# A change to a kernel

A Trainium2 kernel in raw Bass. Each change is traced through the code before it is run; then its result is given, and at the end why.

## The inputs

From the reference program:

~~~python
D_MODEL = 1024
BATCH = 1
SEQ = 1024
DEPTH = 2
CHUNK = 64
N_META = 16
Q_BLOCK = 128
A_HEADS = 4
A_DH = 64
A_DV = 2 * A_DH
A_QK = A_HEADS * 2 * A_DH
A_W = A_HEADS * A_DV
B_HEADS = 8
B_DH = 64
B_W = B_HEADS * B_DH
EVEN_W = A_W + B_W
EVEN_SPLITS = (A_QK, A_QK, A_W, A_W, B_W, B_W, B_W, B_W)
EVEN_IN = 2 * A_QK + 2 * A_W + 4 * B_W
C_HEADS = 8
C_NOPE = 128
C_ROPE = 64
C_DV = 128
C_QK = C_NOPE + C_ROPE
Q_LORA = 512
KV_LORA = 256
C_W = C_HEADS * C_DV
ODD_SPLITS = (Q_LORA, KV_LORA, C_ROPE, C_W)
ODD_IN = Q_LORA + KV_LORA + C_ROPE + C_W
ROPE_THETA = 10000.0
LN_EPS = 1e-5
RMS_EPS = 1e-6
ALPHA = (2.0 * DEPTH) ** 0.25
BETA = (8.0 * DEPTH) ** -0.25
N_EVEN = (DEPTH + 1) // 2
N_ODD = DEPTH // 2
kernel_name = "hybrid_diff_stickbreak_mla_streaming"
_drawn_inputs = setup_inputs
def setup_inputs(seed: int = 0) -> dict:
    key = jax.random.key(seed)
    k = jax.random.split(key, 18)
    n = jax.random.normal
    f32 = jnp.float32
    return {
        "x": n(k[0], (BATCH, SEQ, D_MODEL), f32),
        "meta": n(k[1], (N_META, D_MODEL), f32),
        "ln_g": 1.0 + 0.02 * n(k[2], (DEPTH, D_MODEL), f32),
        "ln_b": 0.02 * n(k[3], (DEPTH, D_MODEL), f32),
        "ev_w_in": n(k[4], (N_EVEN, D_MODEL, EVEN_IN), f32) * D_MODEL ** -0.5,
        "ev_w_out": n(k[5], (N_EVEN, EVEN_W, D_MODEL), f32) * (EVEN_W ** -0.5 * BETA),
        "ev_lam_q1": 0.1 * n(k[6], (N_EVEN, A_DH), f32),
        "ev_lam_k1": 0.1 * n(k[7], (N_EVEN, A_DH), f32),
        "ev_lam_q2": 0.1 * n(k[8], (N_EVEN, A_DH), f32),
        "ev_lam_k2": 0.1 * n(k[9], (N_EVEN, A_DH), f32),
        "ev_subln": 1.0 + 0.02 * n(k[10], (N_EVEN, A_DV), f32),
        "od_w_in": n(k[11], (N_ODD, D_MODEL, ODD_IN), f32) * D_MODEL ** -0.5,
        "od_q_norm": 1.0 + 0.02 * n(k[12], (N_ODD, Q_LORA), f32),
        "od_w_uq": n(k[13], (N_ODD, Q_LORA, C_HEADS * C_QK), f32) * Q_LORA ** -0.5,
        "od_kv_norm": 1.0 + 0.02 * n(k[14], (N_ODD, KV_LORA), f32),
        "od_w_ukv": n(k[15], (N_ODD, KV_LORA, C_HEADS * (C_NOPE + C_DV)), f32) * KV_LORA ** -0.5,
        "od_w_out": n(k[16], (N_ODD, C_W, D_MODEL), f32) * (C_W ** -0.5 * BETA),
    }
def setup_inputs(seed=0):
    import zlib
    import numpy as np
    out = dict(_drawn_inputs(seed))
    spreads = {}
    factors = {'meta': 4.227,
     'ev_lam_q1': 64.0,
     'ev_lam_k1': 6.28,
     'ev_lam_q2': 4.479,
     'ev_lam_k2': 8.0,
     'ev_subln': 8.0,
     'od_q_norm': 8.0,
     'od_w_uq': 2.98,
     'od_kv_norm': 8.0}
    for name, (base, spread) in spreads.items():
        noise = np.random.default_rng([zlib.crc32(name.encode()), seed]).standard_normal(out[name].shape)
        drawn = base * np.exp(spread * noise) if base else spread * noise
        out[name] = jnp.asarray(drawn.astype(out[name].dtype))
    for name, factor in factors.items():
        out[name] = (out[name] * factor).astype(out[name].dtype)
    return out
~~~

## The kernel

This version passes the check below. Parts that the changes do not touch are left out, as marked.

~~~python
import concourse.bass as bass
from concourse import mybir
from collections import namedtuple
from contextlib import ExitStack
import math
import numpy as np
# ... lines 7 to 13 stand in the diff
META, SEQ, D = 16, 1024, 1024
TOK = META + SEQ
KD = D // 128
CHUNK = 64
CHUNKS = [(0, 352), (352, 344), (696, 344)]
X_PIECES = [(k0, 2, *CHUNKS[0]) for k0 in (0, 2, 4, 6)]
X_PIECES += [(k0, 4, *chunk) for chunk in CHUNKS[1:] for k0 in (0, 4)]
NB = SEQ // 128
A_UNITS, B_UNITS, HEADS = 4, 4, 8
UNITS = A_UNITS + B_UNITS
X_FIRST = {(k0, c0): n for n, (k0, _, c0, _) in enumerate(X_PIECES)}
DH = 64
SCALE64 = DH ** -0.5
# ... lines 27 to 32 left out
MASKED = -1.0e30
# ... lines 34 to 36 left out
META_Q = NB
def keys_of(i):
    return META if i == META_Q else META + 128 * (i + 1)
# ... lines 40 to 46 left out
def query_cols(i):
    return (0, META) if i == META_Q else (META + 128 * i, 128)
def proj_cols(s):
    c0, w = CHUNKS[s[3]]
    return (META, w - META) if s[1] in ("g1", "qn", "qr") and s[3] == 0 else (c0, w)
def turns_of(blocks):
    if blocks == [META_Q]:
# ... lines 54 to 56 left out
def group_of(layer, b):
    blocks = [META_Q] if b == META_Q else [b // 2 * 2, b // 2 * 2 + 1]
# ... lines 59 to 63 left out
LAT_NORM_AT = {s: n for n, s in enumerate(LAT_NORMS)}
NO_HI = ("v0", "vn", "cq", "ckv")
KT_OF = {"q0": KD, "k0": KD, "v0": KD, "g0": KD, "cq": KD, "ckv": KD, "kpe": KD, "g1": KD,
# ... lines 67 to 71 left out
def make_groups():
    groups, tsteps = [], []
    pairs = [[2 * j, 2 * j + 1] for j in range(NB // 2)]
    for u in range(A_UNITS):
        groups += [(0, "A", u, 0, b) for b in [[META_Q]] + pairs]
    for u in range(A_UNITS, UNITS):
        groups += [(0, "B", u, m, b) for b in [[META_Q]] + pairs for m in range(2)]
    for u in range(HEADS):
        groups += [(1, "C", u, 0, b) for b in pairs]
    for g, group in enumerate(groups):
        tsteps += [(g, i, slot) for slot, i in enumerate(group[4])]
    return groups, tsteps
GROUPS, TSTEPS = make_groups()
GROUP_STEPS = {g: [t for t in range(len(TSTEPS)) if TSTEPS[t][0] == g] for g in range(len(GROUPS))}
P_OWNER = ["pool" if GROUPS[g][1] == "C" else "dve"
           for g, i, slot in TSTEPS]
FIRST_B = min(t for t in range(len(TSTEPS)) if GROUPS[TSTEPS[t][0]][1] == "B")
def kind_of(t):
    return GROUPS[TSTEPS[t][0]][1]
def unit_groups(layer, u):
    return [g for g in range(len(GROUPS)) if GROUPS[g][0] == layer and GROUPS[g][2] == u]
def chunk_of(i):
    q0, _ = query_cols(i)
    return next(c for c, (c0, w) in enumerate(CHUNKS) if q0 + 128 <= c0 + w)
# ... lines 96 to 98 left out
def queries(u, chunks):
    qn = proj("qn", u)[chunks]
    return between(proj("qr", u)[chunks], qn) if u % 2 == 0 else qn
def before_attention(layer):
    if layer == 0:
        return proj("k0", 0) + proj("v0", 0)[:2] + proj("q0", 0)[:1] + proj("v0", 0)[2:]
# ... lines 105 to 113 left out
    for n, gate in enumerate(gates):
# ... lines 115 to 127 left out
    assert not left and not due
    return out + proj("kn", 0)
def in_attention(layer):
    if layer == 0:
        out = proj("q0", 0)[1:]
        for u in range(UNITS):
            k, v, q = (proj(kind, u + 1) if u + 1 < UNITS else [] for kind in ("k0", "v0", "q0"))
# ... lines 135 to 145 left out
O_STEPS = [("O", 0, b) for b in [META_Q] + list(range(NB))] + [("O", 1, b) for b in range(NB)]
O_AT = {s: n for n, s in enumerate(O_STEPS)}
WEIGHTS = TILES[0] + [("y", n) for n in range(NB + 1)] + TILES[1] + [("y", n) for n in range(NB + 1, 2 * NB + 1)]
WEIGHT_AT = {s: n for n, s in enumerate(WEIGHTS)}
# ... lines 150 to 153 left out
FILLS = [O_STEPS[:2], O_STEPS[NB + 1:NB + 1 + 2]]
# ... lines 155 to 158 left out
class Lines:
# ... lines 160 to 165 left out
    def put(self, engine, line, step, ns, after=(), tail=0, table=None):
        self.lines.setdefault((engine, line), []).append((step, ns, [k for k in after if k], tail, table))
# ... lines 168 to 177 left out
    def run(self):
        while True:
            best = None
            for engine in RANK:
                heads = []
                for rank, line in enumerate(RANK[engine]):
# ... lines 184 to 205 left out
        assert not any(self.lines.values())
# ... lines 207 to 211 left out
def weave(layer):
# ... lines 213 to 223 left out
    def freed(s):
        return ("dve", s) if kind_of(s[1]) == "A" else ("act", s) if kind_of(s[1]) == "B" else ("act", ("E", s[1], 0))
    def made(t):
        return P_OWNER[t], ("C", t)
# ... lines 228 to 233 left out
    for n, s in enumerate(s_steps):
        _, t, m, c = s
        g, i, slot = TSTEPS[t]
        _, kind, u, head, _ = GROUPS[g]
        chunks = score_chunks(i)
        w = chunks[c][1]
        after = [freed(s_steps[n - len(banks)])] if n >= len(banks) else []
        if m == 0 and c == 0 and head == 0:
            cq = chunk_of(i)
# ... lines 243 to 249 stand in the diff
        else:
            L.put("dve", "S", s, 1.06 * w + 150 * (kind == "A") + 70,
                  [("pe", s)] + [made(t - 2)] * (kind == "A" and m == 0 and c == 0 and t - 2 >= t0)
                  + [made(t - 4)] * (kind == "C" and c == 0 and t - 4 >= t0), 90)
        if c == len(chunks) - 1 and kind != "B":
            L.put("dve", "M", ("M", t, m), 210 if c else 90, [("dve", s)], 90)
            n_all = keys_of(i)
            if kind == "A":
                L.put("act", "E", ("E", t, m), 0.85 * n_all + 380, [("dve", ("M", t, m))], 100, "exp")
            else:
                L.put("act", "E", ("E", t, m), 0.85 * n_all + 350 * len(chunks), [("dve", ("M", t, m)), emptied(g)], 100, "exp")
        if c == len(chunks) - 1 and m == maps_of(kind) - 1:
            n_all = keys_of(i)
            if kind == "A":
                L.put("dve", "C", ("C", t), 1.4 * n_all + 800, [("act", ("E", t, 1)), emptied(g)], 90)
            elif kind == "C":
                L.put("dve", "C", ("C", t), 260, [("act", ("E", t, 0))], 90)
                cut = META + 128 * first_tiles(i) if slot else 0
                if slot:
                    L.put("pool", "C", ("C", t, 0), 0.84 * cut + 184, [("dve", ("C", t))], 70)
                L.put("pool", "C", ("C", t), 0.84 * (n_all - cut) + 184, [("dve", ("C", t))], 70)
            else:
                L.put("dve", "C", ("C", t), 2.45 * n_all + 50, [("act", s), emptied(g)], 90)
    ring, stored = [], []
    for g in groups:
        _, kind, u, head, blocks = GROUPS[g]
        turns = turns_of(blocks)
        for k, tiles in enumerate(turns):
            n, cols = 0, 0
            wide = META if blocks == [META_Q] else 256
            for tile in tiles:
                n += sum(not (i != META_Q and tile > i + 1) for i in blocks)
# ... lines 282 to 284 left out
            if kind == "C":
                full, part = full[:1] + [("pool", ("C", GROUP_STEPS[g][1], 0))], full[1:]
# ... lines 287 to 293 left out
            L.put("pe", "X", x, (2 if kind == "B" else 3) * 0.46 * cols + 20 * n,
# ... lines 295 to 298 left out
        if kind == "B":
# ... lines 300 to 309 left out
        elif kind == "C":
# ... lines 311 to 315 left out
        if kind == "A" and g == unit_groups(0, u)[-1]:
# ... lines 317 to 320 left out
        if kind == "C" and g == unit_groups(1, u)[-1] and u + 1 < HEADS:
# ... lines 322 to 326 left out
        kind, u = WEIGHTS[n]
# ... lines 328 to 342 left out
    for at, k in enumerate(WO_ORDER[layer]):
# ... lines 344 to 363 left out
    first_o = O_STEPS[layer * (NB + 1)]
    turn = {s: n for n, s in enumerate(within)}
    for s in within:
        _, kind, u, c = s
        c0, w = CHUNKS[c]
        before = [read(within[turn[s] - 2])] if turn[s] >= 2 else []
# ... lines 370 to 373 left out
        else:
            if c == 0:
                ready = [("pool", ("W", WEIGHT_AT[kind, u]))] if WEIGHT_AT[kind, u] >= first_split else []
            if kind in ("k0", "kn") and u >= 2:
# ... lines 378 to 386 left out
        a, d = {"k0": (700, 870), "q0": (700, 870), "g0": (360, 440), "g1": (360, 440), "rms0": (0, 580),
                "kn": (360, 440), "qn": (360, 440), "qr": (1450, 2700)}.get(kind, (0, 440))
        if kind not in NO_HI:
# ... lines 390 to 407 left out
        if kind in ("q0", "qr"):
            L.put("pool", "Q", s, 1400, [("dve", s)], 70)
        if kind in ("v0", "vn") and c == 2:
# ... lines 411 to 423 left out
    for n, o in enumerate(FILLS[layer]):
# ... lines 425 to 434 left out
def make_orders():
# ... lines 436 to 450 left out
    for layer in range(2):
# ... lines 452 to 454 left out
        else:
            for s in O_STEPS[:NB + 1]:
                every(("OA", *s[1:]), "dve")
                every(s, *[e for e in order if e != "pe" or s not in FILLS[0]])
            for n, s in enumerate(BEFORE[1]):
                if n == 3:
                    every(("OT", 0))
                projected(s)
            every(("L", 0), "sp")
        for engine, steps in weave(layer).run().items():
            order[engine] += steps
    for s in O_STEPS[NB + 1:]:
        if s not in FILLS[1]:
            every(("OA", *s[1:]), "dve")
# ... lines 469 to 474 stand in the diff
N_CONSTS = 7
SLOT = {s: n % 2 for n, s in enumerate(STATIONARY)}
TURN_BEFORE, TURN_BANK = {}, {}
_bank_turns = {}
for _s in PROJ:
    TURN_BANK[_s] = PTURN[_s] % 2
    TURN_BEFORE[_s] = _bank_turns.get(TURN_BANK[_s])
# ... lines 482 to 495 left out
for _s in ORDER["pe"]:
    if _s[0] == "S":
        S_CHUNK[_s[1:]] = len(S_OWNER)
        S_OWNER.append("dve" if kind_of(_s[1]) == "A" else "act")
# ... lines 500 to 502 left out
for _s in ORDER["act"]:
    if _s[0] == "E":
        if kind_of(_s[1]) == "A":
            MAPS_DONE[_s[1:]] = len(MAPS_DONE) + 1
        STATS_DONE[_s[1:]] = len(STATS_DONE) + 1
S_BANK, S_BEFORE, _had = [], [], {}
for _s in ORDER["pe"]:
    if _s[0] == "S":
        _layer = GROUPS[TSTEPS[_s[1]][0]][0]
        _b = SCORE_BANKS[_layer][len(S_BANK) % len(SCORE_BANKS[_layer])]
        S_BEFORE.append(_had.get(_b))
        _had[_b] = len(S_BANK)
        S_BANK.append(_b)
T_TURN, RING, _t, _r = {}, {}, 0, 0
_waiting = []
for _s in ORDER["pe"]:
# ... lines 519 to 537 left out
B_GROUPS = [g for g in range(len(GROUPS)) if GROUPS[g][1] == "B"]
GATED = {g: n + 1 for n, g in enumerate(g for g in B_GROUPS if GROUPS[g][3] == 1)}
P_COUNT = [P_OWNER[:t + 1].count(P_OWNER[t]) * (1 + (P_OWNER[t] == "pool")) for t in range(len(TSTEPS))]
FIRST_C = min(t for t in range(len(TSTEPS)) if GROUPS[TSTEPS[t][0]][1] == "C")
LAST_T = {g: T_TURN[g, len(turns_of(GROUPS[g][4])) - 1] for g in range(len(GROUPS))}
V_TILES = [[0, 1, 2], [3, 4, 5], [6, 7, 8]]
STORES = [s for s in ORDER["sp"] if s[0] in ("F", "Y")]
STORE_AT = {s: n for n, s in enumerate(STORES)}
LAT_SUMS = [(kind, c, j) for kind, c in LAT_NORMS for j in range(LAT_TILES[kind])]
LAT_SQ_AT = {s: n for n, s in enumerate(LAT_SUMS)}
LAT_ADD_AT = {s: n for n, s in enumerate(s for s in LAT_SUMS if s[2])}
# ... lines 549 to 552 left out
def trunk_kernel(nc, ht, x, meta, w0, wo0, w1, wuq_n, wuq_r, wukv, wo1, lng, lnb, lam, subln,
                 qnorm, kvnorm, dist, masks, eyeb, rope, out):
    yd = nc.dram_tensor("y_scratch", (2, UNITS, 128, TOK), F32, kind="Internal").ap()
    gd = nc.dram_tensor("gate_scratch", (HEADS, 128, TOK), F32, kind="Internal").ap()
    hd = nc.dram_tensor("h1_scratch", (SEQ, D), F32, kind="Internal").ap()
    ctx = ExitStack()
    with ctx:
        def sem(name):
            return ctx.enter_context(nc.semaphore(name))
        def sb(name, shape, dt, where=ctx):
            return where.enter_context(nc.sbuf_tensor(name, shape, dt))
        with ExitStack() as st:
            big = sb("big", [128, 2, KD, TOK], F32R, st)
        woraw = sb("woraw", [128, 2, KD, TOK], F32)
        wraw = sb("wraw", [128, 2, KD * 128], F32)
        wsp = sb("wsp", [128, 2, 2, KD, 128], F32R)
        eye = sb("eye", [128, 128], F32)
        ones = sb("ones", [128, 128], F32)
        eyebf = sb("eyebf", [128, 128], BF16)
# ... lines 572 to 578 stand in the diff
        st = ExitStack()
        kst = sb("kst", [128, 2, 2, TOK], F32R, st)
        ot = sb("ot", [128, TOK], F32, st)
        vtok = sb("vtok", [128, 2, 2, 9, 128], F32R, st)
        qst = sb("qst", [128, 2, 2, TOK], F32R, st)
# ... lines 584 to 592 stand in the diff
        ring = sb("ring", [128, NRING, 2, 512], F32R, st)
        tb = sb("tb", [128, 2, 2, TOK], F32, st)
        pb = sb("pb", [128, 2, 2, TOK], F32, st)
        st.close()
        st = ExitStack()
        pre = [sb("pre_keys", [128, 2, D], F32, st)]
        sb("pad_to_values", [128, 5 * TOK - 2 * D], F32, st)
        pre.append(sb("pre_values", [128, 2, D], F32, st))
        st.close()
        st = ExitStack()
        h1t = sb("h1t", [128, 2, KD, TOK], F32R, st)
        st2 = ExitStack()
        sb("pad_to_res", [128, 2, D], F32, st2)
        res = sb("res", [128, 2, D], F32, st2)
        sb("pad_to_tb", [128, 236], F32, st2)
        xres = sb("xres", [128, 2, D], F32, st2)
        lngb = sb("lngb", [128, 2, D], F32, st2)
        st2.close()
        st2 = ExitStack()
        lraw = sb("lraw", [128, QL_T + KVL_T, TOK], F32, st2)
        gtmp = sb("gtmp", [128, 2, TOK], F32, st2)
        st2.close()
        st.close()
        st = ExitStack()
        kh = sb("kh", [128, 2, 2, TOK], F32R, st)
        qh = sb("qh", [128, 2, TOK], F32R, st)
        qpe = sb("qpe", [128, 2, 2, TOK], F32R, st)
        vtok1 = sb("vtok1", [128, 2, 2, 9, 128], F32R, st)
        vt1 = sb("vt1", [128, TOK], F32, st)
        gate1 = sb("gate1", [128, TOK], F32, st)
        ot1 = sb("ot1", [128, TOK], F32, st)
        ring1 = sb("ring1", [128, NRING, 2, 512], F32R, st)
        pb1 = sb("pb1", [128, 2, 2, TOK], F32, st)
        ropet = sb("ropet", [128, 2, TOK], F32, st)
        kpe = sb("kpe", [128, TOK], F32R, st)
        rtmp = sb("rtmp", [128, 2, 352], F32, st)
        lsq = rtmp
        st.close()
        st = ExitStack()
        xres1 = sb("xres1", [128, 2, D], F32, st)
        sb("pad_to_qpe", [128, 6 * TOK - 2 * D], F32, st)
        res1 = sb("res1", [128, 2, D], F32, st)
        sb("pad_to_ropet", [128, 4 * TOK - 2 * D + 4 * 9 * 128 + 3 * TOK + NRING * 1024 + 4 * TOK], F32, st)
        lngb1 = sb("lngb1", [128, 2, D], F32, st)
        st.close()
        bank = [ctx.enter_context(nc.psum_tensor(f"bank{n}", [128, 512], F32)) for n in range(8)]
        PO = bank[7]
# ... lines 640 to 644 left out
        names = """consts const_pool x_in_0 x_in_1 x_in_2 x_in_3 x_in_4 x_in_5 x_in_6 x_in_7 x_hi x_split
            w_raw_0 w_raw_1 w_ready y_split wo_hi wo_split_pool wo_split_dve
            wo_in_0 wo_in_1 wo_in_2 wo_in_3 wo_in_4 wo_in_5 wo_in_6 wo_in_7 proj_done proj_hi proj_evac proj_read rms_log rms_inverse q_copied lat_sq lat_add lat_sum lat_root lat_norm lat_split
            s_done s_free_dve s_free_act max_ready exp_done inverted v_cleared v_stepped y_gated p_ready_dve p_ready_pool
# ... lines 649 to 652 left out
        S = {n: sem(n) for n in names}
        def raw_out(layer, k):
            return pre[k // 2][:, k % 2, :] if layer == 0 and k < EARLY_WO else woraw[:, 1, k, 0:D]
        def lat_bank(kind, c):
            return bank[(2 if kind == "ncq" else 5) + c]
        def out_bank(n, half):
            if n == NB:
                return bank[(4, 7)[half]]
            return bank[2 * ((n - (NB + 1) * (n > NB)) % 2) + half]
# ... lines 662 to 670 left out
        def rhs_of(kind):
            if kind in ("q0", "k0", "v0", "g0"):
# ... lines 673 to 676 left out
        def w_src(kind, u):
            if kind in ("q0", "k0", "v0", "g0"):
                return w0[u, "qkvg".index(kind[0])]
# ... lines 680 to 696 left out
        def group_cols(g):
            blocks = GROUPS[g][4]
            return (0, META) if blocks == [META_Q] else (META + 128 * blocks[0], 256)
        @block.sync
        def _(sp):
# ... lines 702 to 718 left out
            def out_weight(layer, k):
# ... lines 720 to 724 left out
                if layer and k == QL_T + KVL_T:
                    sp.wait_ge(S["y_done"], NB + 1)
# ... lines 727 to 733 left out
            for n, (k0, kn, c0, w) in enumerate(X_PIECES):
# ... lines 735 to 737 left out
            sp.dma_start(eyebf[:, :], eyeb).then_inc(S["consts"], 16)
            sp.dma_start(mask[:, :, :], masks).then_inc(S["consts"], 16)
            sp.dma_start(distt[:, :], dist).then_inc(S["consts"], 16)
            sp.dma_start(lamv[:, :, :], lam).then_inc(S["consts"], 16)
# ... lines 742 to 744 left out
            for s in ORDER["sp"]:
# ... lines 746 to 749 left out
                if s[0] == "P":
                    if s == ("P", "cq", 0, 0):
                        sp.wait_ge(S["tr_lo"], T_TURN[("O", 0, NB - 1), 1] + 1)
                        all_arrived(sp, "h_stored", NB)
                        sp.dma_start(ropet[:, :, :], rope).then_inc(S["rope_in"], 16)
                    if s[1] == "g1" and s[3] == len(CHUNKS) - 1:
                        sp.wait_ge(S["proj_evac"], PTURN[s] + 1)
                        sp.dma_start(gd[s[2], :, META:TOK], gtmp[:, s[2] % 2, META:TOK]).then_inc(slot("g_stored", s[2]), 16)
# ... lines 758 to 771 left out
                if s[0] == "L":
# ... lines 773 to 776 left out
                    sp.dma_start(gate1[:, META:TOK], gd[s[1], :, META:TOK]).then_inc(S["g_loaded"], 16)
                if s[0] == "O" and O_AT[s] in (0, NB + 1):
# ... lines 779 to 781 left out
                    else:
                        sp.wait_ge(S["p_ready_dve"], P_COUNT[FIRST_C - 1])
# ... lines 784 to 805 left out
        def _(pool):
# ... lines 807 to 818 left out
            def split(hi, lo, raw):
                pool.wait_ge(S["pool_step"], tick(nc.gpsimd.tensor_scalar(hi, raw, 1.0, 1.0, ALU.mult, ALU.mult)))
# ... lines 821 to 854 left out
            def out_weight(layer, k):
                pool.wait_ge(S["wo_hi"], KD * layer + WO_ORDER[layer].index(k) + 1)
# ... lines 857 to 998 left out
        def _(act):
# ... lines 1000 to 1127 left out
            def turned_weights(g, k):
# ... lines 1129 to 1134 left out
                A(R[0:rows, r % NRING, 0, 0:w], bank[T_BANK[t]][0:rows, 0:w], ACT.Copy).then_inc(S["tr_hi"], 1)
# ... lines 1136 to 1151 left out
            def store_block(s):
# ... lines 1153 to 1162 left out
                act.dma_start(dst[128 * b:128 * b + 128, a:D], (res1 if layer else res)[:, n % 2, a:D])\
                    .then_inc(slot("h_stored", NB * layer + b), 16)
            def turned_h(s):
                b = s[2]
                c0, w = query_cols(b)
                for k in range(2):
                    t = T_TURN[s, k]
                    act.wait_ge(S["tr_done"], t + 1)
                    A(h1t[:, 0, 4 * k:4 * k + 4, c0:c0 + w],
                      bank[T_BANK[t]][:, :].rearrange("p (j c) -> p j c", j=4)[:, :, 0:w], ACT.Copy).then_inc(S["tr_hi"], 1)
# ... lines 1173 to 1222 left out
        def _(dve):
            V = nc.vector
            step = [0]
            def then(ins):
                step[0] += 1
                ins.then_inc(S["dve_step"], 1)
                dve.wait_ge(S["dve_step"], step[0])
            def constants():
# ... lines 1231 to 1236 left out
                V.tensor_scalar(rmsg[:, 7:8], rmsg[:, 0:1], 0.0, None, ALU.mult).then_inc(S["lam_exp"], 1)
# ... lines 1238 to 1249 left out
            def rotate(s, cc, w):
                src = bank[TURN_BANK[s]][:, 0:w]
                dve.wait_ge(S["rope_in"], 16)
                V.tensor_tensor(rtmp[:, 1, 0:w], src, ropet[:, 0, cc], ALU.mult).then_inc(S["proj_read"], 1)
                then(V.tensor_tensor(rtmp[:, 0, 0:w], rtmp[:, 0, 0:w], ropet[:, 1, cc], ALU.mult))
                then(V.tensor_tensor(rtmp[:, 1, 0:w], rtmp[:, 0, 0:w], rtmp[:, 1, 0:w], ALU.add))
            def evacuate(s):
# ... lines 1257 to 1269 left out
                elif kind == "q0":
                    for m in range(2):
                        ins = V.scalar_tensor_tensor(
                            out=qst[0:64, m, 1, cc], in0=src[64 * m:64 * m + 64, 0:w],
                            scalar=q_scale(u), in1=lo_hi(qst[0:64, m, 0, cc]), op0=ALU.mult, op1=ALU.subtract)
                elif kind in ("v0", "vn"):
                    ins = V.tensor_copy((vt1 if kind == "vn" else vt)[:, cc], src[:, 0:w])
                elif kind == "g0" and u < A_UNITS:
                    ins = V.scalar_tensor_tensor(out=gate[:, cc], in0=gate[:, cc], scalar=1.0, in1=src[:, 0:w],
                                                 op0=ALU.add, op1=ALU.mult)
                elif kind == "g0":
                    ins = V.tensor_tensor(gate[:, cc], src[:, 0:w], gate[:, cc], ALU.mult)
                elif kind == "g1":
                    ins = V.tensor_tensor(gtmp[:, u % 2, cc], src[:, 0:w], gtmp[:, u % 2, cc], ALU.mult)
                elif kind == "rms0":
                    dve.wait_ge(S["proj_evac"], PTURN["P", "g0", u, c] + 1)
                    ins = V.scalar_tensor_tensor(out=ot[:, cc], in0=ot[:, cc], scalar=rmsg[:, 0:1], in1=gate[:, cc],
                                                 op0=ALU.mult, op1=ALU.mult)
                elif kind in ("cq", "ckv"):
                    if (kind, u, c) == ("cq", 1, 0):
                        all_arrived(dve, "h_stored", NB)
                    ins = V.tensor_copy(lraw[:, u + (QL_T if kind == "ckv" else 0), cc], src[:, 0:w])
                elif kind == "kpe":
                    rotate(s, cc, w)
                    then(V.tensor_copy(kpe[:, cc], rtmp[:, 1, 0:w]))
                    ins = V.tensor_tensor(kpe[64:128, cc], rtmp[64:128, 1, 0:w], lo_hi(kpe[64:128, cc]), ALU.subtract)
                elif kind == "qr":
# ... lines 1297 to 1300 left out
                    then(last)
# ... lines 1302 to 1322 left out
            def normalise(kind, c, k):
# ... lines 1324 to 1326 left out
                for j in (t0 + k, t0 + k + 1):
                    ins = V.scalar_tensor_tensor(out=lraw[:, j, c0:c0 + w], in0=lraw[:, j, c0:c0 + w],
                                                 scalar=rmsg[:, 1 + j:2 + j], in1=lat_bank(kind, c)[:, 0:w],
                                                 op0=ALU.mult, op1=ALU.mult)
# ... lines 1331 to 1337 left out
            def scores(t, m, c):
                g, i, slot = TSTEPS[t]
                kind = GROUPS[g][1]
                if kind == "B":
                    return
                rows = META if i == META_Q else 128
                mx = stat[0:rows, t % 4, 3 * m + c:3 * m + c + 1]
                chunks = score_chunks(i)
                c0, w = chunks[c]
                b = S_CHUNK[t, m, c]
                if kind == "C" and c == 0 and t - 4 >= FIRST_C:
                    p_ready(dve, t - 4)
                dve.wait_ge(S["s_done"], b + 1)
                src = bank[S_BANK[b]][0:rows, 0:w]
                if kind == "A":
                    if m == 0 and c == 0 and t >= 2:
                        p_ready(dve, t - 2)
                    d0 = 128 * (NB - 1) + META if i == META_Q else 128 * (NB - 1 - i)
                    V.tensor_tensor_reduce(out=tb[0:rows, t % 2, m, c0:c0 + w], in0=src,
                                           in1=distt[0:rows, d0 + c0:d0 + c0 + w], scale=1.0, scalar=-3.0e38,
# ... lines 1358 to 1361 left out
            def maxima(t, m):
                g, i, slot = TSTEPS[t]
                layer, kind, u, head, _ = GROUPS[g]
                if kind == "B":
                    return
                rows = META if i == META_Q else 128
# ... lines 1368 to 1379 left out
                else:
                    V.tensor_scalar(nm, mx, -factor, None, ALU.mult).then_inc(S["max_ready"], 1)
            def weights(t):
# ... lines 1383 to 1385 left out
                rows = META if i == META_Q else 128
                st_ = lambda a, b: stat[0:rows, t % 4, a:b]
                P = bufs(layer)["pb"][0:rows, g % 2, slot, :]
                chunks = score_chunks(i)
                if kind != "C":
                    p_free(dve, g)
                if kind == "A":
                    dve.wait_ge(S["exp_done"], MAPS_DONE[t, 1])
                    then(V.reciprocal(st_(12, 14), st_(8, 10)))
                    V.tensor_scalar(P[:, 0:n], tb[0:rows, t % 2, 0, 0:n], st_(12, 13), None, ALU.mult)
                    then(V.tensor_scalar(st_(14, 15), st_(13, 14), small[0:rows, 59:60], None, ALU.mult))
                    V.scalar_tensor_tensor(out=P[:, 0:n], in0=tb[0:rows, t % 2, 1, 0:n], scalar=st_(14, 15), in1=P[:, 0:n],
# ... lines 1398 to 1406 stand in the diff
                        then(V.reduce_sum(st_(12, 13), st_(8, 8 + len(chunks)), AX_X))
                        V.reciprocal(st_(13, 14), st_(12, 13)).then_inc(S["inverted"], 1)
                    else:
                        V.reciprocal(st_(13, 14), st_(8, 9)).then_inc(S["inverted"], 1)
            def turned_weights(g, k):
                R = bufs(GROUPS[g][0])["ring"]
                t, r = T_TURN[g, k], RING[g, k]
                rows, w = turn_extent(g, k)
                dve.wait_ge(S["tr_hi"], t + 1)
                V.tensor_tensor(R[0:rows, r % NRING, 1, 0:w], bank[T_BANK[t]][0:rows, 0:w],
                                lo_hi(R[0:rows, r % NRING, 0, 0:w]), ALU.subtract).then_inc(S["tr_lo"], 1)
            def output(g):
                layer, kind, u, head, blocks = GROUPS[g]
                B = bufs(layer)
                c0, w = group_cols(g)
                O = B["ot"]
# ... lines 1423 to 1428 left out
                if kind == "C":
                    arrived(dve, "y_stored", STORE_AT["Y", g - 4] if u == HEADS - 1 else STORE_AT["Y", g] - 2)
                if kind == "B":
# ... lines 1432 to 1435 left out
                    rows = slice(DH * head, DH * head + DH)
                    dve.wait_ge(S["o_tmp"], B_GROUPS.index(g) + 1)
                    for i in blocks:
                        q0, rows_ = query_cols(i)
                        at = slice(q0 - c0, q0 - c0 + (META if i == META_Q else 128))
                        last = 0 if i == META_Q else i + 1
# ... lines 1442 to 1445 left out
                else:
                    dve.wait_ge(S["g_loaded"], 16 * (u + 1))
                    dve.wait_ge(S["pv_done"], RING[g, len(turns_of(blocks)) - 1] + 1)
                    V.tensor_tensor(O[:, c0:c0 + w], PO[:, 0:w], gate1[:, c0:c0 + w], ALU.mult).then_inc(S["o_evac"], 1)
            def out_weight(layer, k):
                dve.wait_ge(S["wo_hi"], KD * layer + WO_ORDER[layer].index(k) + 1)
                V.tensor_tensor(wok[:, 1, k, :], raw_out(layer, k), lo_hi(wok[:, 0, k, :]), ALU.subtract)\
                    .then_inc(S["wo_split_dve"], 1)
            def gated(s):
# ... lines 1455 to 1457 left out
                V.tensor_tensor(ot[:, :], ot[:, :], sq[:, :], ALU.mult).then_inc(S["unit_done"], 1)
            def add_block(s):
                _, layer, b = s
                n = O_AT[s]
                rows = META if b == META_Q else 128
# ... lines 1463 to 1465 left out
                if n == 2 * NB:
# ... lines 1467 to 1469 left out
                if n - (NB + 1) * layer >= 2:
                    before = O_STEPS[n - 2]
                    if before[2] != META_Q:
                        arrived(dve, "h_stored", NB * layer + before[2])
                    if layer == 0:
                        dve.wait_ge(S["tr_done"], T_TURN[before, 1] + 1)
                def add_half(half):
                    hs = slice(512 * half, 512 * half + 512)
                    return V.scalar_tensor_tensor(out=rs[0:rows, n % 2, hs], in0=xr[0:rows, n % 2, hs], scalar=ALPHA,
                                                  in1=out_bank(n, half)[0:rows, :], op0=ALU.mult, op1=ALU.add)
# ... lines 1480 to 1482 left out
                if n == 2 * NB:
                    then(add_half(0))
# ... lines 1485 to 1493 left out
                then(stats(1))
                V.bn_aggr(small[0:rows, o + 12:o + 14], small[0:rows, o:o + 12]).then_inc(S["ln_stats"], 1)
            def norm_block(s):
                _, layer, b = s
                n = O_AT[s]
                rows = META if b == META_Q else 128
# ... lines 1500 to 1503 left out
                then(V.scalar_tensor_tensor(out=rs[0:rows, n % 2, :], in0=rs[0:rows, n % 2, :],
                                            scalar=small[0:rows, o + 12:o + 13], in1=lg[0:rows, 0, :],
                                            op0=ALU.subtract, op1=ALU.mult))
                dve.wait_ge(S["ln_root"], n + 1)
                then(V.reciprocal(small[0:rows, o + 15:o + 16], small[0:rows, o + 14:o + 15]))
                cuts = (0, D // 2, D) if n == 2 * NB else (0, D)
                for a, b in zip(cuts, cuts[1:]):
                    V.scalar_tensor_tensor(out=rs[0:rows, n % 2, a:b], in0=rs[0:rows, n % 2, a:b],
                                           scalar=small[0:rows, o + 15:o + 16], in1=lg[0:rows, 1, a:b],
                                           op0=ALU.mult, op1=ALU.add).then_inc(S["h_ready" if b == D else "h_half"], 1)
            def turned_h(s):
                b = s[2]
                c0, w = query_cols(b)
                for k in range(2):
                    t = T_TURN[s, k]
                    dve.wait_ge(S["tr_hi"], t + 1)
                    V.tensor_tensor(h1t[:, 1, 4 * k:4 * k + 4, c0:c0 + w],
                                    bank[T_BANK[t]][:, :].rearrange("p (j c) -> p j c", j=4)[:, :, 0:w],
# ... lines 1522 to 1524 left out
            for s in ORDER["dve"]:
                if s[0] == "P" and s != PROJ[0]:
                    evacuate(s)
                    if s == ("P", "k0", 0, 1):
# ... lines 1529 to 1543 left out
                elif s[0] == "C":
# ... lines 1545 to 1564 left out
        def _(pe):
            mm = nc.tensor.matmul
            def start_clock():
                pe.wait_ge(S["const_pool"], 4)
                for _ in range(10):
                    mm(bank[7][:, 0:128], ones[:, :], eye[:, :], start=True, stop=True)
# ... lines 1571 to 1579 left out
            def project(s):
# ... lines 1581 to 1584 left out
                rhs, k0 = rhs_of(kind)
                if c == 0:
                    pe.wait_ge(S["w_ready"], WEIGHT_AT[kind, u] + 1)
                if kind == "cq" and u == 0:
                    pe.wait_ge(S["tr_lo"], T_TURN[("O", 0, (c0 + w - 1 - META) // 128), 1] + 1)
                bank_free(s)
                if (kind, u, c) == ("cq", 0, 0):
                    pe.wait_ge(S["y_evac"], NB - 1)
                if (kind, u, c) == ("kn", 0, 0):
                    pe.wait_ge(S["lat_split"], 2 * len(CHUNKS))
                dst = bank[TURN_BANK[s]][:, 0:w]
                for k in range(kt):
                    if turn < len(CHUNKS) and (k, c0) in X_FIRST:
                        pe.wait_ge(S["x_split"], X_FIRST[k, c0] + 1)
                    for a, b in ((0, 0), (0, 1), (1, 0)):
                        last = k == kt - 1 and a == 1
                        ins = mm(dst, wsp[:, SLOT[kind, u], a, k, :], rhs[:, b, k0 + k, c0:c0 + w],
# ... lines 1602 to 1606 left out
            def norm_sum(s):
# ... lines 1608 to 1611 left out
                mm(bank[TURN_BANK[s]][:, 0:w], ones[:, :], sq[:, c0:c0 + w], start=True, stop=True)\
                    .then_inc(S["proj_done"], 1)
            def latent_sum(kind, c):
                w = CHUNKS[c][1]
                pe.wait_ge(S["lat_add"], LAT_ADD_AT[kind, c, LAT_TILES[kind] - 1] + 1)
                mm(lat_bank(kind, c)[:, 0:w], ones[:, :], lsq[:, LAT_NORM_AT[kind, c] % 2, 0:w], start=True, stop=True)\
                    .then_inc(S["lat_sum"], 1)
            def turn_v(s):
# ... lines 1620 to 1632 left out
                for j, tile in enumerate(V_TILES[k]):
                    c0, _ = (0, META) if tile == 0 else (META + 128 * (tile - 1), 128)
                    ins = nc.tensor.transpose(bank[T_BANK[t]][:, 128 * j:128 * j + 128], v[:, c0:c0 + 128], eye[:, :])
                ins.then_inc(S["tr_done"], 1)
            def scores(t, m, c):
# ... lines 1638 to 1640 left out
                chunks = score_chunks(i)
                c0, w = chunks[c]
                if m == 0 and c == 0 and head == 0:
                    cq = chunk_of(i)
                    if layer:
                        pe.wait_ge(S["proj_evac"], PTURN["P", "qn", u, cq] + 1)
                    pe.wait_ge(S["q_copied"], Q_COPY["P", "qr" if layer else "q0", u - u % 2 if layer else u, cq])
                b = S_CHUNK[t, m, c]
                if S_BEFORE[b] is not None:
# ... lines 1650 to 1656 stand in the diff
                else:
                    j = m if kind == "A" else head
                    prods = [(qst[:, j, a, qc], kst[:, u % 2, j, c0:c0 + w]) for a in (0, 1)]
# ... lines 1660 to 1668 stand in the diff
                weights = bufs(layer)["pb"]
                t = T_TURN[g, k]
                if k == 0:
                    for slot, t_ in enumerate(GROUP_STEPS[g]):
                        p_ready(pe, t_, int(kind == "C" and slot == 1))
                if kind == "C" and any(tile > first_tiles(blocks[1]) for tile in turns_of(blocks)[k]):
                    p_ready(pe, GROUP_STEPS[g][1])
                if T_BEFORE[t] is not None:
                    pe.wait_ge(S["tr_lo"], T_BEFORE[t] + 1)
                at = 0
                for tile in turns_of(blocks)[k]:
                    for slot, i in enumerate(blocks):
                        if i != META_Q and tile > i + 1:
                            continue
                        rows = META if i == META_Q else 128
                        k0, wide = (0, META if i == META_Q else 128) if tile == 0 else (META + 128 * (tile - 1), 128)
                        ins = nc.tensor.transpose(bank[T_BANK[t]][0:wide, at:at + rows],
                                                  weights[0:rows, g % 2, slot, k0:k0 + wide], eye[0:rows, 0:rows])
                        at += rows
                ins.then_inc(S["tr_done"], 1)
            def product(g, k):
                layer, kind, u, head, blocks = GROUPS[g]
                B = bufs(layer)
                turns = turns_of(blocks)
                w_all = META if blocks == [META_Q] else 256
# ... lines 1694 to 1699 left out
                for part in (0, 1):
# ... lines 1701 to 1703 left out
                    for tile in turns[k]:
                        wide = w_all if (tile == 0 or tile <= blocks[0] + 1) else 128
                        o0 = w_all - wide
                        rows = META if blocks == [META_Q] else 128
                        v = B["vtok"]
                        if kind == "B":
# ... lines 1710 to 1712 left out
                        for j, l in enumerate(prods):
                            ins = mm(PO[:, o0:o0 + wide], l, B["ring"][0:rows, r % NRING, part, at:at + wide],
# ... lines 1715 to 1718 left out
            def out_block(s):
# ... lines 1720 to 1722 left out
                if n > (NB + 1) * layer + 1:
                    pe.wait_ge(S["y_evac"], n - 1)
                elif n in (0, NB + 1):
# ... lines 1726 to 1733 left out
                for half, k in turns:
                    if n in (0, NB + 1) and half == 0:
                        pe.wait_ge(S["wo_split_" + WO_OWNER[layer][k]], WO_AT[layer, k])
                    for a, c in ((0, 0), (0, 1), (1, 0)):
                        last = half == 1 and k == tiles[-1] and a == 1
                        ins = mm(out_bank(n, half)[:, :], wsp[:, SLOT["y", n], a, k, :],
# ... lines 1740 to 1743 left out
                        else:
                            if n == 2 * NB and (half, k, a) == (0, tiles[-1], 1):
                                ins.then_inc(S["y_half"], 1)
                            yield
            def turn_h(s):
                _, layer, b = s
                n = O_AT[s]
                rows = META if b == META_Q else 128
                pe.wait_ge(S["h_ready"], n + 1)
                if b == META_Q:
                    pe.wait_ge(S["y_gated"], GATED[unit_groups(0, UNITS - 1)[-1]])
                for k in range(2):
                    t = T_TURN[s, k]
                    pe.wait_ge(S["tr_lo"], T_BEFORE[t] + 1)
                    for j in range(4):
                        ins = nc.tensor.transpose(bank[T_BANK[t]][:, 128 * j:128 * j + rows],
# ... lines 1760 to 1765 left out
            for s in ORDER["pe"]:
# ... lines 1767 to 1802 left out
def kernel(**inputs):
# ... lines 1804 to 1806 left out
    a = {k: np.asarray(v) for k, v in inputs.items()}
# ... lines 1808 to 1810 left out
    h = np.concatenate([a["meta"], a["x"][0]], 0)
    ht = h.T.reshape(KD, 128, TOK).transpose(1, 0, 2)
    w_in = a["ev_w_in"][0]
    part = {"A": [0, 512, 1024, 1536], "B": [2048, 2560, 3072, 3584]}
    w0 = np.stack([np.stack([tiles(w_in[:, o + 128 * (u % 4):o + 128 * (u % 4) + 128])
                             for o in part["A" if u < A_UNITS else "B"]]) for u in range(UNITS)])
# ... lines 1817 to 1820 left out
    w1.append(tiles(np.concatenate([pe_cols, pe_cols], 1)))
    w1 += [tiles(w_od[:, 832 + 128 * h_:960 + 128 * h_]) for h_ in range(HEADS)]
    w1 = np.stack(w1)
    wuq = a["od_w_uq"][0]
    wuq_n = np.stack([tiles(wuq[:, 192 * h_:192 * h_ + 128]) for h_ in range(HEADS)])
    wuq_r = np.stack([tiles(np.concatenate([wuq[:, 192 * h_ + 128:192 * h_ + 192] for h_ in (2 * j, 2 * j + 1)], 1))
                      for j in range(HEADS // 2)])
    wkv = a["od_w_ukv"][0]
    wukv = np.stack([np.stack([tiles(wkv[:, 256 * h_ + 128 * z:256 * h_ + 128 * z + 128]) for z in range(2)])
                     for h_ in range(HEADS)])
    wo0 = a["ev_w_out"][0].reshape(KD, 128, D).transpose(1, 0, 2)
# ... lines 1832 to 1840 stand in the diff
    ang = np.arange(TOK, dtype=np.float32)[None, :] * inv[:, None]
    cos, sin = np.cos(ang), np.sin(ang)
    rope = np.stack([np.tile(cos, (4, 1)), np.tile(np.concatenate([-sin, sin], 0), (2, 1))], 1).astype(np.float32)
    arrays = dict(ht=ht, x=a["x"][0], meta=a["meta"], w0=w0, w1=w1, wuq_n=wuq_n, wuq_r=wuq_r, wukv=wukv,
                  wo0=wo0, wo1=wo1, lng=a["ln_g"], lnb=a["ln_b"], lam=lam, subln=a["ev_subln"].reshape(128, 1),
                  qnorm=a["od_q_norm"][0].reshape(QL_T, 128).T, kvnorm=a["od_kv_norm"][0].reshape(KVL_T, 128).T,
                  dist=dist, masks=masks, eyeb=eyeb, rope=rope)
    nc = _bacc.Bacc("TRN2", target_bir_lowering=False, num_devices=1)
    feed, args = {}, {}
    for name, v in arrays.items():
        v = np.ascontiguousarray(v)
# ... lines 1852 to 1854 left out
    args["lam"] = args["lam"].to_broadcast([128, 4, DH])
# ... lines 1856 to 1858 left out
~~~

## The check

Each version is built for the chip and then run in the instruction-level simulator with its race detector on. The run must end, and the outputs must be finite and agree with the reference within bounds. A version can fail by a data race, a semaphore race, a deadlock, NaN or inf, wrong values, a read of memory that it has not written, or a refusal by the build. The simulator fills memory that was never written with NaN and refuses most reads of bytes that still belong to an earlier tile.

## Change 1, to the kernel above

~~~diff
--- before.py
+++ after.py
@@ -7,7 +7,6 @@
 F32 = mybir.dt.float32
 F32R = mybir.dt.float32r
 BF16 = mybir.dt.bfloat16
-F16 = mybir.dt.float16
 ALU = mybir.AluOpType
 ACT = mybir.ActivationFunctionType
 AX_X = mybir.AxisListType.X
@@ -243,7 +242,7 @@
             copied = ("P", "qr", u - u % 2, cq) if layer else ("P", "q0", u, cq)
             after += [("pool", copied)] if copied in within else []
             after += [evacuated(("P", "qn", u, cq))] if layer else []
-        masked = c == len(chunks) - 1 and not (i == META_Q and kind == "A")
+        masked = c == len(chunks) - 1 and kind == "C"
         L.put("pe", "S", s, pe_ns(w) * (5 if layer else 2) + 57 * masked, after, 170)
         if kind == "B":
             L.put("act", "S", s, 0.87 * w + 60, [("pe", s)] + [made(max(t - 4, FIRST_B - 1))] * (c == 0), 100, "sigmoid")
@@ -469,6 +468,8 @@
         every(s, *[e for e in order if e not in ("pe", "sp") or s not in FILLS[1]])
     return order
 ORDER = make_orders()
+assert max(n for n, s in enumerate(ORDER["dve"]) if s[0] == "S" and kind_of(s[1]) == "A") < \
+    ORDER["dve"].index(("C", FIRST_B))
 WO_AT = {(n, k): [s for s in ORDER[WO_OWNER[n][k]] if s[0] == "WO"].index(("WO", n, k)) + 1
          for n in range(2) for k in range(KD)}
 PTURN = {s: n for n, s in enumerate(PROJ)}
@@ -572,7 +573,6 @@
         mask = sb("mask", [128, 2, 128], BF16)
         stat = sb("stat", [128, 4, 16], F32)
         small = sb("small", [128, 64], F32)
-        lamv = sb("lamv", [128, 4, DH], F32)
         eps = sb("eps", [128, 2], F32)
         rmsg = sb("rmsg", [128, 8], F32)
         wok = big[:, :, :, 0:D]
@@ -584,9 +584,12 @@
         vt = sb("vt", [128, TOK], F32, st)
         gate = sb("gate", [128, TOK], F32, st)
         sq = sb("sq", [128, TOK], F32, st)
+        st2 = ExitStack()
+        lamv = sb("lamv", [128, 4, DH], F32, st2)
+        st2.close()
         otmp = sb("otmp", [64, 256], F32, st)
         vlast = sb("vlast", [64, 2, 2, NB + 1], F32, st)
-        distt = sb("distt", [128, TOK], F16, st)
+        distt = sb("distt", [128, TOK], F32, st)
         st2 = ExitStack()
         xin = sb("xin", [128, KD, TOK], F32, st2)
         st2.close()
@@ -1398,9 +1401,12 @@
                                            op0=ALU.mult, op1=ALU.add).then_inc(S["p_ready_dve"], 1)
                 elif kind == "B":
                     dve.wait_ge(S["s_free_act"], S_FREED[S_CHUNK[t, 0, len(chunks) - 1]])
+                    if t == FIRST_B:
+                        then(V.tensor_copy(distt[:, TOK - 128:TOK], mask[:, 1, :]))
                     skip = tb[0:rows, t // 2 % 2, t % 2, 0:n]
-                    V.tensor_tensor_scan(P[:, 0:n][:, ::-1], skip[:, ::-1], skip[:, ::-1], 1.0, ALU.mult, ALU.bypass)\
-                        .then_inc(S["p_ready_dve"], 1)
+                    k0 = TOK - 128 if i == META_Q else TOK - n
+                    V.tensor_tensor_scan(P[:, 0:n][:, ::-1], skip[:, ::-1], distt[0:rows, k0:k0 + n][:, ::-1], 1.0,
+                                         ALU.mult, ALU.max).then_inc(S["p_ready_dve"], 1)
                 else:
                     dve.wait_ge(S["s_free_act"], S_FREED[S_CHUNK[t, 0, len(chunks) - 1]])
                     if len(chunks) > 1:
@@ -1650,7 +1656,7 @@
                     pe.wait_ge(S["s_free_" + S_OWNER[S_BEFORE[b]]], S_FREED[S_BEFORE[b]])
                 dst = bank[S_BANK[b]][:, 0:w]
                 qc = slice(q0, q0 + 128)
-                masked = c == len(chunks) - 1 and not (i == META_Q and kind == "A")
+                masked = c == len(chunks) - 1 and kind == "C"
                 if kind == "C":
                     prods = [(qh[:, a, qc], kh[:, u % 2, b_, c0:c0 + w]) for a, b_ in ((0, 0), (0, 1), (1, 0))]
                     prods += [(qpe[:, u % 2, a, qc], kpe[:, c0:c0 + w]) for a in (0, 1)]
@@ -1660,9 +1666,8 @@
                 for k, (l, r) in enumerate(prods):
                     ins = mm(dst, l, r, start=(k == 0), stop=(k == len(prods) - 1 and not masked))
                 if masked:
-                    dw = META if i == META_Q else 128 if kind == "B" else CHUNK
-                    ins = mm(bank[S_BANK[b]][:, w - dw:w], eyebf[:, :],
-                             mask[:, 1, 0:dw] if kind == "B" else mask[:, 0, 128 - dw:128], start=False, stop=True)
+                    ins = mm(bank[S_BANK[b]][:, w - CHUNK:w], eyebf[:, :], mask[:, 0, 128 - CHUNK:128],
+                             start=False, stop=True)
                 ins.then_inc(S["s_done"], 1)
             def turn_weights(g, k):
                 layer, kind, u, head, blocks = GROUPS[g]
@@ -1832,9 +1837,11 @@
     wo1 = a["od_w_out"][0].reshape(KD, 128, D).transpose(1, 0, 2)
     lam = np.stack([a["ev_lam_q1"][0], a["ev_lam_k1"][0], a["ev_lam_q2"][0], a["ev_lam_k2"][0]])[None]
     r, c = np.arange(128)[:, None], np.arange(TOK)[None, :]
-    dist = -np.abs(128 * (NB - 1) + META + r - c).astype(np.float16)
     k = np.arange(128)[None, :]
-    masks = np.stack([np.where((k // CHUNK) > (r // CHUNK), MASKED, 0.0), np.where(k >= r, MASKED, 0.0)], 1)\
+    hidden = np.where((k // CHUNK) > (r // CHUNK), MASKED, 0.0)
+    dist = -np.abs(128 * (NB - 1) + META + r - c).astype(np.float32)
+    dist[:, TOK - 128:] = np.where(hidden < 0, MASKED, dist[:, TOK - 128:])
+    masks = np.stack([hidden, np.where(k >= r, 1.0, 0.0)], 1)\
         .astype(ml_dtypes.bfloat16)
     eyeb = np.eye(128).astype(ml_dtypes.bfloat16)
     inv = (np.float32(10000.0) ** (-np.arange(32, dtype=np.float32) / np.float32(32))).astype(np.float32)
~~~

### Trace

1. Diff in order.
 - `F16` is removed.
 - In `weave`, `masked` becomes `kind == "C"`.
 - A new assert on `ORDER["dve"]` compares A-kind score steps with `("C", FIRST_B)`.
 - `lamv` (1024 B) leaves the permanent area and overlays the start of `otmp`.
 - `distt` goes from fp16 (2080 B) to fp32 (4160 B), so `xin`, `ring`, `tb` and `pb` move up.
 - The B scan takes `distt` as its second operand with `ALU.max`, after a one-time copy of `mask[:, 1, :]` into the last 128 columns.
 - PE drops the mask matmul for A and B.
 - On the host, `dist` holds MASKED entries and `masks[:,1]` holds 1/0.

2. Kind A mask. Is the hidden region at the right columns?
 - For block i, `d0 = 128 * (NB - 1 - i)` and keys run to 16+128(i+1), so the read ends at 128·8+16 = 1040 = TOK for i = 0, 3 and 7 alike.
 - The last 128 columns are therefore always the query's own block. `hidden` is nonzero only for k≥64, r<64, which is the region the old `mask[:, 0, 128 - dw:128]` covered with dw=64.
 - META_Q reads columns 912..927, rows 0..15. There `hidden` is 0 and the distance is −|r−k|, as before.
 - The op of `tensor_tensor_reduce` is left out. An additive distance is what the old −1e30 plus distance implies, and fp32 holds the sum.

3. PE groups. With `masked` false, the last product gets `stop=(k == len(prods) - 1 and not masked)` true, and `s_done` is still incremented once. C keeps `w - CHUNK:w` against `mask[:, 0, 64:128]`, both 64 wide. C has no META_Q block, so dropping the `dw` choice loses nothing.

4. B scan values. The old state was skip·state, with skip = 1 at masked keys. The new one is max(skip·state, d), starting from 1.0 at the highest key.
 - Row 5, last block: keys 127..5 have d=1, and skip·state ≤ 1, so the state stays 1. Keys 4..0 have d=0, so the product survives.
 - Earlier columns c<912 hold −|912+r−c| < 0, so max returns the product.
 - n=144 gives k0=896 and n=1040 gives k0=0; both end at 1040. META_Q uses k0=912, n=16 and rows 0..15, where the copied k≥r entries are correct.
 - The outputs at masked keys are 1 as before, so the stepped-value product sees the same P.
 - The scan operands are all fp32 SBUF on the same start partition.

5. The copy into `distt`. Does an A score still need the old columns?
 - The weave makes B's first ACT score wait for `made(max(t - 4, FIRST_B - 1))`, the last A weights on DVE, which follow every A score. The assert checks the same order in the DVE list.
 - DVE is a strict FIFO, and the last A weights wait on `exp_done`, which follows completed scores.
 - The read after the copy is covered by `then(...)`, which waits on `dve_step`. The Trainium skill's "VectorE: DVE Perf Modes" names such a semaphore among the cures for a stale same-engine read after write.
 - `mask` was loaded under `consts`. Other readers of `distt` after A are none in print.

6. `lamv` over `otmp`. Bases from the start of the area, here and below to within some tens of bytes: kst 0, ot 16640, vtok 20800, qst 39232, vt 55872, gate 60032, sq 64192, otmp 68352, vlast 69376, distt 69520.
 - `lamv` takes 68352..69376, exactly `otmp`. `pre_values` ends at 28992 and `xin` starts at about 73680, so no startup load touches it.
 - Its consumer is `constants()`, and its result in `small` feeds the A weights. `otmp` belongs to B groups, reached only through DVE's later `p_ready_dve`. The reads are long complete.

7. Space. The overlay gives NRING: h1t 66560 + 8192 + 8192 + 944 = 83888 for `xres`, and the old tb start is 71600 + 4096·NRING, equal at NRING = 3.
 - New, about: ring 73680, tb 85968, pb 102608, top 119248. xin ends at about 106960, below the top.
 - Permanent, by the sizes alone: 66560+8192+16384+512+512+256+512+256+256+8+32 = 93480.
 - The sum is 212728 against about 212,800. The old sum was 211672. It fits by less than 100 B.
 - Layer 1's own chain tops at 116736, below 119248.

8. That arithmetic exposes a stale pad. `pad_to_tb` remains 236 words, so `xres` is about 83888..92080 while `tb` now starts at about 85968. The first 2080 B of `xres[:, 0]` lie on ring slot 2 (about 81872..85968), mostly its low part. `lngb` at about 92080..100272 stays inside `tb`. `res` at 74752..82944 already lay over the ring.

9. Can the first `xres` load hit live ring data?
 - SP waits `S["p_ready_dve"], P_COUNT[FIRST_C - 1]`. That frees `tb` only; the last B group's transposes, `turned_weights` and products on slot 2 come after it. On this wait alone the DMA into `xres[0:16, 0]` would race.
 - SP is one in-order stream, however. `every(s, ...)` for the layer 0 O steps is appended after `weave(0)`, and `FILLS[0]` is excluded only for PE.
 - `STORES` shows that the Y stores are SP steps. The store of the last B group needs gated output, thus `o_evac`, thus finished products and ring reads.
 - If that Y step sits in the weave on SP, the O load is ordered behind the ring. The Y put (lines 300 to 309) and its wait are left out, so the closure is likely but not printed in full.

10. Later overlap. `xres` slot 0 is refilled for n=2, when DVE has passed the first add, itself after `output(g)` of the last group in DVE order. The ring is dead then. `cq` 1 waits for `h_stored` before `lraw` covers `xres`. `ropet` at 101440..109760 now overlaps the tail of `tb` and part of `pb`, and it waits for `tr_lo` of the last O step, after both are dead.

11. The name `F16`. The printed uses are gone; the lines at 1852 to 1854 are left out and nothing printed there names it. `mask` values 0 and 1 are exact in bf16.

12. Weighing. The arithmetic, the overlay of `lamv` and the space all close. The riskiest access is the first `xres` DMA over ring slot 2. It closes if SP's last Y store precedes the O step, as `order[engine] += steps` suggests; otherwise the first failure would be a data race. The forecast is a pass, with that race as the main doubt.

Verdict before the run: it passes the check (chance of passing: 60 in 100).

### Result

The version failed with a data race.

~~~text
RaceCondition: Single-core race (core 0)
READ(ring) without proper synchronization with prior op WRITE(xres) that updates res_in_0 to 16, but this READ only waited on res_in_0 >= 0. The prior op is SDMA packets on HWDGE queue of SP (qSPDynamicHW) engines 0,1,2,3,4,5,6,7,8,9,10,11,12,13,14,15 (#80 on engine 0).
Prior Instruction I-197 :  SP DMACopy out=[dt.float32@xres_set:[[2048, 16], [1, 1024]]] in=[dt.float32@in_meta_set:[[1024, 16], [1, 1024]]] queue=qSPDynamicHW mode=Copy oob_is_err=True cce_op=AluOpType.bypass single_packet=False ant_dge_precooked=True  update:S[res_in_0]+=16
Current Instruction I-13251 :  PE Matmult wait:S[tr_lo]>=195 out=[dt.float32@bank7_set:[[512, 128], [1, 256]]] in=[dt.float32r@ring_set+2560:[[3072, 128], [1, 256]], dt.float32r@vtok_set+2304:[[4608, 128], [1, 128]]] start_tensor_calc=False stop_tensor_calc=False tile_size=(128, 128) tile_position=(0, 0)  update:S[pv_done]++1
~~~

## Trying a fix

Steps 8 and 9 name it. `ring_set+2560` is slot 2, part 1, about bytes 83920..84944. I-197 fills `xres[0:16, 0]` from about 83888, and I-13251 waits only on `tr_lo`. `pad_to_tb` needs 520 more words, 756, so `xres` starts at `tb`, which the existing wait already frees.

~~~diff
--- before.py
+++ after.py
@@ -608,5 +608,5 @@
         sb("pad_to_res", [128, 2, D], F32, st2)
         res = sb("res", [128, 2, D], F32, st2)
-        sb("pad_to_tb", [128, 236], F32, st2)
+        sb("pad_to_tb", [128, 756], F32, st2)
         xres = sb("xres", [128, 2, D], F32, st2)
         lngb = sb("lngb", [128, 2, D], F32, st2)
~~~

`xres` becomes about 85968..94160 and `lngb` about 94160..102352, both inside `tb`, about 85968..102608, so no DMA touches `ring`. The total is unchanged because the chain ends below 119248. The new risk is `lngb` reaching about 900 B into `ropet` at 101440, but that load waits for `tr_lo` of the last O step and for `h_stored`. `gtmp` overlapped both tensors before. A fault hidden behind this race is the remaining doubt. Chance of passing: 88 in 100.

The patched version passed the check.

The run confirms the try: with `pad_to_tb` at 756 the race is gone and nothing new shows. The patched version was not run on a chip. It cures the fault by moving `xres` off `ring`; it adds no wait and gives up neither an overlap nor a part of the change. The forecast's "so no DMA touches `ring`" is too wide: the startup loads into `xin`, about 73680..106960, still cover those bytes, before `ring` is in use, and the layer 0 stores read `res`, 74752..82944, which also lies over them. Its "both tensors" holds for `xres` and `lngb` at their old places, not for `ropet`: `gtmp`, 91520..99840, ends below 101440. The lines that issue the loads of `xres` and `lngb` are left out, so for their places in SP's order the try rests on the run. No other printed pad needs mending.

## Why change 1 failed

A DMA may write bytes only after their last earlier use; where that use is another engine's compute, the waits ahead of it, taken together and through what they imply, must prove that this use is done. `P_COUNT[FIRST_C - 1]` proves that for `tb`, not for `ring`, whose transposed weights are made and used later. Before the change `ring` ended exactly where `xres` began, so that wait sufficed. On a chip unsynchronised access to the same memory is a real hazard, by the Trainium skill's architecture page.

The trace in hindsight. Steps 8 and 9 reached the cause. Step 9 then discounted it: "the closure is likely but not printed in full". It assumed that an SP Y store for the last B group stood ahead of the O load and waited for that group's products. No printed line shows such a wait. `STORES` shows only that stores are SP steps, and appending the O steps after `weave(0)` gives list order, not a wait on `pv_done` or `o_evac`.

The printed code already told against the guess. The name `pad_to_tb` states the intent that `xres` begin at `tb`, and the printed guard covers exactly `tb`. The new layout broke that intent, so the race should have carried the verdict. Step 12 repeated the assumption as "It closes if".

As sums of the sizes, those in steps 6 and 7 recount correctly. The patched version changes the pad alone and passes, so no second fault that the check finds was hidden.

To carry over. When a buffer inside an overlaid area grows, recompute each literal pad in the parallel layouts and check that every shifted overlap is still ordered after the last use of the bytes it covers. Where the printed lines show no such order, do not assume that a left-out line supplies it.
